# A change to a kernel

A Trainium2 kernel in raw Bass. Each change is traced through the code before it is run; then its result is given, and at the end why.

## The inputs

From the reference program:

~~~python
D_MODEL = 1024
BATCH = 1
SEQ = 512
DEPTH = 2
GRID_W = 64
CTX_LEN = 256
EPS = 1e-6
N_BRANCH = 4
BR_W = 512
CONV_K = 31
RET_HEADS = 4
RET_DIM = BR_W // RET_HEADS
MLSTM_HEADS = 4
MLSTM_DIM = BR_W // MLSTM_HEADS
MLSTM_CONV_K = 3
MLSTM_GATES = 4 * MLSTM_HEADS
ATTN_HEADS = 8
ATTN_KV_HEADS = 2
ATTN_DIM = BR_W // ATTN_HEADS
WINDOW = 128
BLOCK = 128
CHUNK = 128
ROPE_BASE = 10000.0
NEG_INIT = -1e30
PEER_HEADS = 8
PEER_KEYS = 128
PEER_EXPERTS = PEER_KEYS * PEER_KEYS
PEER_QDIM = 256
PEER_TOPK = 16
PEER_TOKENS = 128
CONV_IN = 2 * BR_W
RET_IN = 4 * BR_W
MLSTM_IN = 4 * BR_W + MLSTM_GATES
ATTN_IN = ATTN_HEADS * ATTN_DIM + 2 * ATTN_KV_HEADS * ATTN_DIM
GATE_IN = N_BRANCH * D_MODEL
IN_SPLITS = (CONV_IN, RET_IN, MLSTM_IN, ATTN_IN, GATE_IN)
P_IN = CONV_IN + RET_IN + MLSTM_IN + ATTN_IN + GATE_IN
kernel_name = "hybrid_gated_dit_peer_block"
~~~

The reference program's inputs, by name, type and shape:

~~~text
x: float32 [1, 512, 1024]
c: float32 [1, 1024]
ctx: float32 [1, 256, 1024]
c_ctx: float32 [1024]
mod_w: float32 [2, 1024, 6144]
mod_b: float32 [2, 6144]
norm1_g: float32 [2, 1024]
norm2_g: float32 [2, 1024]
w_in: float32 [2, 1024, 10000]
conv_w: float32 [2, 31, 512]
conv_b: float32 [2, 512]
conv_ln_g: float32 [2, 512]
conv_ln_b: float32 [2, 512]
ret_decay: float32 [2, 2, 4]
mlstm_conv_w: float32 [2, 3, 1024]
mlstm_conv_b: float32 [2, 1024]
mlstm_gate_b: float32 [2, 4, 4]
attn_sink: float32 [2, 8]
w_branch: float32 [2, 4, 512, 1024]
w_out: float32 [2, 1024, 1024]
peer_wq: float32 [2, 1024, 2048]
peer_keys: float32 [2, 2, 128, 128]
peer_u: float32 [2, 16384, 1024]
peer_v: float32 [2, 16384, 1024]
final_g: float32 [1024]
~~~

## The kernel

This version passes the check below. Parts that the changes do not touch are left out, as marked.

~~~python
# ... lines 1 to 5 stand in the diff
from concourse import mybir
P = 128
D = 1024
KD = D // P
CTX, LAT = 256, 512
TOK = CTX + LAT
NB = TOK // P
CB = CTX // P
DEPTH = 2
GRID_W = 64
BR = 512
BB = BR // P
NH = 4
TAPS = 31
AH, AD, AKV = 8, 64, 2
EPS = 1e-6
NEG = -1e30
HEADS, TOPK, KEYS = 8, 16, 128
EXPERTS = KEYS * KEYS
SLOTS = HEADS * TOPK
# ... lines 26 to 32 left out
W = 256
E1 = P + 1
RING = 4
COLS = 4
MOD_RING = 4
# ... lines 38 to 43 stand in the diff
F32 = mybir.dt.float32
U32 = mybir.dt.uint32
ALU = mybir.AluOpType
ACT = mybir.ActivationFunctionType
AX = mybir.AxisListType.X
# ... lines 49 to 54 left out
C0, L0 = Pass("c0", 0, 0, CTX, True), Pass("l0", 0, CTX, LAT, True)
C1, L1 = Pass("c1", 1, 0, CTX, False), Pass("l1", 1, CTX, LAT, True)
PASSES = (C0, L0, C1, L1)
def blocks_of(p):
    return list(range(p.t0 // P, (p.t0 + p.n) // P))
# ... lines 60 to 66 left out
    return [d for d in range(2) if p.t0 == 0 or c != (nb - 1 if d == 0 else 0)]
# ... lines 68 to 75 stand in the diff
    first: int
# ... lines 77 to 79 left out
def gather_tables():
    buffer, before = {}, {}
# ... lines 82 to 99 left out
CONST = {}
def const_table():
    parts, at = [], 0
# ... lines 103 to 105 left out
        CONST[name] = (at, a.shape[-1])
# ... lines 107 to 145 left out
ENG = ("tensor", "vector", "scalar")
# ... lines 147 to 156 left out
        self.sems, self.count, self.marks = {}, {}, {}
# ... lines 158 to 162 left out
    def done(self, ins, sem, step=None, by=1):
# ... lines 164 to 168 left out
    def at(self, *step):
        sem, value = self.known[step] if self.known else ("first_building", 1)
        return self.sem(sem), value
    def mark(self, step, sem):
        self.sem(sem)
        self.marks[step] = (sem, self.count[sem])
# ... lines 175 to 185 left out
def build(nc, ins, out, known):
    ctx = ExitStack()
    with ctx:
        fl = Flow(nc, ctx, known)
        at = fl.at
# ... lines 191 to 198 left out
        banks = [ctx.enter_context(nc.psum_tensor(f"bank{i}", [P, 512], F32)) for i in range(8)]
        CT, PR, SM = take(NCONST), take(NPAR), take(640)
# ... lines 201 to 204 left out
        GAP, YP, XS = take(W), take(D), take(D)
# ... lines 206 to 211 left out
        def const(name):
            at, n = CONST[name]
            return CT[:, at:at + n]
# ... lines 215 to 218 left out
        def small(n):
            a = SM[:, sm_at[0]:sm_at[0] + n]
            sm_at[0] += n
            assert sm_at[0] <= 640
            return a
        SIL = small(KD * 2)
        SC1, SH1 = small(2 * KD), small(2 * KD)
        LG, KDEC, CDEC, QDEC = small(8), small(8), small(8), small(8)
        SINK = small(AH)
# ... lines 228 to 234 stand in the diff
        BN = [small(2 * 6) for _ in range(2)]
        MV = [small(2 * 2) for _ in range(2)]
        DN = [[small(2) for _ in range(2)] for _ in range(2)]
        EPSC = small(1)
        ident = const("ident")
        def rows4(a, b):
            return a.rearrange("p (b t) -> p b t", b=b)
        def lay(base, *sizes):
            got, x = [], base
            for n in sizes:
                got.append(MA[:, x:x + n])
                x += n
            assert x <= MAN, (x, MAN)
            return got
        def HTk(p):
            return HT[:, 0:KD * p.n].rearrange("p (k t) -> p k t", k=KD)
# ... lines 251 to 258 stand in the diff
            return rows4(x, 2), rows4(xn, 2), sq
# ... lines 260 to 262 left out
        def ret_work(p, h):
            nb = p.n // P
            base = 2 * BB * LAT if p.out else 0
# ... lines 266 to 277 left out
        def mls_work(p):
            nb = p.n // P
            base = 3 * BB * LAT if p.out else 0
            k, v_, cols, m, c_, y, es, kw, yc, pad = lay(base, 2 * p.n, nb * 2 * E1, nb * 2 * P, p.n, 2 * 2 * 2 * E1, nb * W,
# ... lines 282 to 285 left out
            return dict(K=rows4(k, 2), Kf=k, V=v_.rearrange("p (t x e) -> p t x e", t=nb, x=2),
                        cols=cols.rearrange("p (t a r) -> p t a r", t=nb, a=2), m=m,
                        C=c_.rearrange("p (d s e) -> p d s e", d=2, s=2), y=rows4(y, nb), es=rows4(es, 2), kw=rows4(kw, 2),
# ... lines 289 to 296 stand in the diff
        ODD = MA[:, 0:4 * BB * LAT].rearrange("p (c f t) -> p c f t", c=16, f=2)
# ... lines 298 to 331 left out
        def w_view(a, k):
            return a.rearrange("(k p) n -> p k n", p=P)
        PLAN = []
        def plan(name, parts):
            PLAN.append((name, parts))
        def whole(src, k=KD):
            return [(lambda w: w[:, 0:k * W].rearrange("p (k n) -> p k n", k=k), src)]
        for l in range(DEPTH):
            for g in range(MOD_GROUPS):
# ... lines 341 to 344 left out
        for p in PASSES:
# ... lines 346 to 375 left out
            for f in range(len(halves_of(p))):
                for j in range(D // W):
                    for i in range(4):
                        plan(("gate", pn, f, j, i), cols(C_GATE + i * D + j * W))
                        plan(("branch", pn, f, j, i), whole(w_view(ins["w_branch"][l, i], BB)[:, :, j * W:(j + 1) * W], BB))
                for j in range(D // W):
                    plan(("out", pn, f, j), whole(w_view(ins["w_out"][l], KD)[:, :, j * W:(j + 1) * W]))
                for j in range(HEADS * 256 // W):
                    plan(("wq", pn, f, j), whole(w_view(ins["peer_wq"][l], KD)[:, :, j * W:(j + 1) * W]))
        SLOT = {name: n for n, (name, _) in enumerate(PLAN)}
# ... lines 386 to 402 left out
                    fl.mark(("end", self.name, self.stg), self.sem)
# ... lines 404 to 411 left out
            def step(self, *step):
                fl.count[self.sem] += 1
                if step:
                    fl.marks[step] = (self.sem, fl.count[self.sem])
                return fl.sem(self.sem), 1
            def latest(self, but=0):
                return fl.sem(self.sem), fl.count[self.sem] - but
        def side_by_side(win, main, side, steps, share, costs=None):
            each = known[("cost", win)] if known else []
            total, past, given = sum(each) or 1.0, 0.0, 0
            for n, cost in enumerate(main):
                if costs is not None:
                    costs.append(cost)
                past += each[n] if each else 0.0
                while given < min(steps, int(steps * past / (total * share))) if each else False:
                    next(side)
                    given += 1
            for _ in range(steps - given):
# ... lines 430 to 436 stand in the diff
        def _(eng):
            mn, pr = Thread(eng, "tensor"), Thread(eng, "tensor")
            mm = nc.tensor.matmul
            def turn(dst, src, eye):
                return nc.tensor.transpose(dst, src, eye)
            def bank(name):
                g = len(order)
                order.append(name)
                banks_of[name] = g % BANKS
# ... lines 446 to 451 stand in the diff
                return WRr[:, n % RING, 0:k * W].rearrange("p (k n) -> p k n", k=k)
# ... lines 453 to 479 left out
            def mod():
# ... lines 481 to 483 left out
                for l in range(DEPTH):
                    for g in range(MOD_GROUPS):
                        b = bank(("mod", l, g))
                        for half in range(KD // MOD_K):
# ... lines 488 to 490 left out
                            for k in range(half * MOD_K, (half + 1) * MOD_K):
                                for j in range(COLS):
                                    i = mm(b[32 * j:32 * j + 2, 0:W], SIL[:, 2 * k:2 * k + 2],
                                           w[:, k % MOD_K, j * W:(j + 1) * W], start=(k == 0), stop=(k == KD - 1),
                                           tile_position=(0, 32 * j))
                            i.then_inc(*mn.step())
                            used(name)
# ... lines 498 to 503 stand in the diff
                        b = bank(("xT", p.name, t, half))
                        eng.wait_ge(*at("xn", p.name, t))
                        for k in range(4):
                            kk = half * 4 + k
                            i = turn(b[:, k * P:(k + 1) * P], xn[:, x % 2, kk * P:(kk + 1) * P], ident)
                        i.then_inc(*mn.step("full", ("xT", p.name, t, half)))
                    yield 2.2
                yield 0.1
# ... lines 512 to 693 left out
            def attn(p):
# ... lines 695 to 709 left out
                for h in range(2):
                    for m in range(2):
                        yield from columns("aq", p, h, m)
# ... lines 713 to 768 stand in the diff
                for j in range(D // W):
# ... lines 770 to 875 left out
                fl.mark(("end", "tensor", call.name), pr.sem)
            def mixer(p):
                yield from norm(p)
                yield from normed(p)
            def normed(p):
                if p.out:
                    yield from conv(p)
                    yield from alternate(conv_tail(p), ret(p, 0))
                else:
                    yield from ret(p, 0)
                yield from ret_scan(p, 0)
                yield from ret(p, 1)
                yield from ret_scan(p, 1)
                yield from alternate(rows(p), mls(p, 0))
                yield from mls_scan(p, 0)
                yield from mls(p, 1)
                yield from mls_scan(p, 1)
                yield from attn(p)
                if p.out:
                    yield from tail(p, 0)
# ... lines 896 to 909 left out
            side, costs = peer(PL0), []
            side_by_side("t0", tail(L0, 1), side, ROUTE + SLOTS, 1.0, costs)
            fl.marks[("cost", "t0")] = costs
# ... lines 913 to 927 stand in the diff
            fl.marks[("cost", "t1")] = costs
            for _ in side:
# ... lines 930 to 933 left out
        def _(eng):
# ... lines 935 to 941 left out
                v.tensor_tensor(raw, b[:, 0:p.n], const(sin), ALU.mult).then_inc(*mn.step("read", (tag + "_rot", p.name, m)))
                eng.wait_ge(*mn.latest())
                v.tensor_tensor(dst, dst, raw, ALU.add).then_inc(*mn.step(tag + "_roped", p.name, m))
            def mod():
# ... lines 946 to 948 left out
                for l in range(DEPTH):
                    for g in range(MOD_GROUPS):
                        eng.wait_ge(*at("full", ("mod", l, g)))
                        b = bank_of(("mod", l, g))
                        for j in range(COLS):
                            v.tensor_tensor(mod_rows(MR, j, l)[:, g, :], b[32 * j:32 * j + 2, 0:W], mod_rows(MB, j, l)[:, g, :],
                                            ALU.add).then_inc(*mn.step("read", ("mod", l, g)))
                    fl.mark(("mod_rows", l), mn.sem)
# ... lines 957 to 962 stand in the diff
                    for s in range(2):
                        v.scalar_tensor_tensor(SC1[:, s * KD:(s + 1) * KD], SC1[:, s * KD:(s + 1) * KD], 1.0,
                                               par("n1g"), ALU.add, ALU.mult).then_inc(*mn.step())
# ... lines 966 to 972 left out
                for x in range(nb + 1):
# ... lines 974 to 982 left out
                        v.tensor_scalar(xn[:, x % 2, :], norm_rows(p, x), RSB[:, t:t + 1], None, ALU.mult).then_inc(*mn.step("xn", pn, t))
                    if x:
# ... lines 985 to 987 left out
                        for k in range(4):
                            kk = 4 + k
                            v.tensor_scalar(HTk(p)[:, kk, (x - 1) * P:x * P], b[:, k * P:(k + 1) * P],
                                            SC1[:, s * KD + kk:s * KD + kk + 1], SH1[:, s * KD + kk:s * KD + kk + 1],
                                            ALU.mult, ALU.add).then_inc(*mn.step("read", ("xT", pn, t, 1)))
                    yield 0
            def conv(p):
# ... lines 995 to 1003 stand in the diff
                for h in range(2):
# ... lines 1005 to 1043 left out
                    v.tensor_tensor(y[:, m, :], y[:, m, :], b[:, 0:p.n], ALU.subtract).then_inc(*mn.step("read", ("conv", "mean", pn)))
# ... lines 1045 to 1154 left out
                        fl.mark(("read", ("rB", pn, h, c)), mn.sem)
# ... lines 1156 to 1181 left out
                v.tensor_scalar(F_[0:64, :], b[64:128, 0:p.n], GB[64:128, 1:2], None, ALU.add).then_inc(*mn.step("read", ("mgate", pn)))
# ... lines 1183 to 1324 left out
                            fl.mark(("read", ("mAB", pn, h, d, c, x)), mn.sem)
# ... lines 1326 to 1355 left out
            def attn(p):
# ... lines 1357 to 1367 left out
                for h in range(2):
# ... lines 1369 to 1371 left out
                    if p.t0:
                        for m in range(2):
                            rope("aq", p, 2 * h + m, "cosA", "sinA", A["raw"][:, m, :], aq[:, 2 * h + m, :])
# ... lines 1375 to 1437 stand in the diff
                pn = p.name
                n = 0
                for j in range(D // W):
                    for i_ in range(4):
                        for m in range(2):
                            yield 0
                            eng.wait_ge(*at("gsig", pn, f, j, i_, m))
                            eng.wait_ge(*at("full", ("branch", pn, f, j, i_, m)))
# ... lines 1446 to 1449 left out
                                v.tensor_tensor(acc, b[:, 0:W], g, ALU.mult).then_inc(*mn.step("read", ("branch", pn, f, j, i_, m)))
                            else:
                                eng.wait_ge(*mn.latest())
                                v.tensor_tensor(PRD, b[:, 0:W], g, ALU.mult).then_inc(*mn.step("read", ("branch", pn, f, j, i_, m)))
# ... lines 1454 to 1476 left out
                        v.tensor_tensor(TMP[:, j % 2, :], b[:, 0:W], GA[:, j, :], ALU.mult).then_inc(*mn.step("read", ("out", pn, j, t)))
# ... lines 1478 to 1568 left out
                fl.mark(("read", ("idxT", it)), r.sem)
# ... lines 1570 to 1666 left out
                fl.mark(("end", "vector", call.name), pr.sem)
            def mixer(p):
                yield from norm(p)
                yield from normed(p)
            def normed(p):
                if p.out:
                    yield from conv(p)
                    yield from alternate(conv_tail(p), ret(p, 0))
                else:
                    yield from ret(p, 0)
                yield from ret_scan(p, 0)
                yield from ret(p, 1)
                yield from ret_scan(p, 1)
                yield from alternate(rows(p), mls(p, 0))
                yield from mls_scan(p, 0)
                yield from mls(p, 1)
                yield from mls_scan(p, 1)
                yield from attn(p)
                if p.out:
                    yield from tail(p, 0)
# ... lines 1687 to 1694 left out
            side = peer(PC0)
            side_by_side("l0", mixer(L0), side, ROUTE + 3 * SLOTS, 0.9)
            for _ in side:
                pass
            pr.part("peer1")
# ... lines 1700 to 1713 stand in the diff
            for _ in side:
# ... lines 1715 to 1729 left out
        def _(eng):
# ... lines 1731 to 1739 left out
                eng.wait_ge(*mn.latest())
# ... lines 1741 to 1747 stand in the diff
                    eng.wait_ge(*at("rabs", l))
                    act(T8[1], T8[0], ACT.Exp, scale=-1.0).then_inc(*mn.step())
                    eng.wait_ge(*mn.latest())
                    act(T8[2], T8[1], ACT.Ln, bias=1.0).then_inc(*mn.step("rln", l))
                    eng.wait_ge(*at("lg", l))
                    for d in range(2):
                        act(KDEC[:, 4 * d:4 * d + 4], LG[:, 4 * d:4 * d + 4], ACT.Exp,
                            scale=const("coldown" if d == 0 else "colup")).then_inc(*mn.step())
# ... lines 1756 to 1758 left out
                for x in range(nb + 1):
# ... lines 1760 to 1765 left out
                    if x:
# ... lines 1767 to 1770 left out
                        for k in range(4):
                            act(HTk(p)[:, k, (x - 1) * P:x * P], b[:, k * P:(k + 1) * P], ACT.Identity,
                                bias=SH1[:, s * KD + k:s * KD + k + 1], scale=SC1[:, s * KD + k:s * KD + k + 1])\
                                .then_inc(*mn.step("read", ("xT", pn, t, 0)))
                    yield 0
# ... lines 1776 to 1784 stand in the diff
                        for m in range(2):
# ... lines 1786 to 1792 left out
                                fl.mark(("read", (tag, pn, 2 * h + m)), mn.sem)
# ... lines 1794 to 1807 left out
                fl.mark(("read", ("conv", "var", pn)), mn.sem)
# ... lines 1809 to 1836 left out
                            fl.mark(("read", (tag, pn, c)), mn.sem)
# ... lines 1838 to 1847 left out
                        fl.mark(("read", ("rg", pn, 2 * h + m)), mn.sem)
# ... lines 1849 to 1871 left out
                        fl.mark(("read", ("rS", pn, h, c)), mn.sem)
# ... lines 1873 to 1889 left out
                        fl.mark(("read", ("rA", pn, h, c)), mn.sem)
# ... lines 1891 to 1899 left out
                        fl.mark(("read", ("ryT", pn, h, c)), mn.sem)
# ... lines 1901 to 1931 left out
                    fl.mark(("read", (tag, pn, c)), mn.sem)
# ... lines 1933 to 1956 left out
                        fl.mark(("read", ("mo", pn, 2 * h + m)), mn.sem)
# ... lines 1958 to 2014 left out
            def attn(p):
# ... lines 2016 to 2024 left out
                fl.mark(("read", ("ak", pn, 0)), mn.sem)
# ... lines 2026 to 2042 left out
                for h in range(2):
                    for m in range(2):
# ... lines 2045 to 2050 left out
                        act(dst, bank_of(("aq", pn, c))[:, 0:p.n], ACT.Copy).then_inc(*mn.step("aq_raw", pn, c))
                        fl.mark(("read", ("aq", pn, c)), mn.sem)
                        yield 0
                    if p.t0:
                        for m in range(2):
# ... lines 2056 to 2088 stand in the diff
                        eng.sem_inc(*mn.step())
# ... lines 2090 to 2105 left out
                            fl.mark(("read", ("gate", pn, f, j, i_, m)), mn.sem)
# ... lines 2107 to 2156 left out
                        fl.mark(("read", ("score", pn, t, g)), mn.sem)
# ... lines 2158 to 2170 left out
            def peer(call):
# ... lines 2172 to 2184 left out
                    fl.mark(("read", ("wT", it)), pr.sem)
# ... lines 2186 to 2196 left out
                def x_in(it):
# ... lines 2198 to 2205 stand in the diff
                    t = call.blocks[it - call.first]
# ... lines 2207 to 2241 left out
                fl.mark(("end", "scalar", call.name), pr.sem)
            def mixer(p):
                yield from norm(p)
                yield from normed(p)
            def normed(p):
                if p.out:
                    yield from conv(p)
                    yield from alternate(conv_tail(p), ret(p, 0))
                else:
                    yield from ret(p, 0)
                yield from ret_scan(p, 0)
                yield from ret(p, 1)
                yield from ret_scan(p, 1)
                yield from alternate(rows(p), mls(p, 0))
                yield from mls_scan(p, 0)
                yield from mls(p, 1)
                yield from mls_scan(p, 1)
                yield from attn(p)
                if p.out:
                    yield from tail(p, 0)
# ... lines 2262 to 2269 left out
            side = peer(PC0)
# ... lines 2271 to 2273 left out
            pr.part("peer1")
# ... lines 2275 to 2288 stand in the diff
            for _ in side:
# ... lines 2290 to 2352 left out
        def _(eng):
# ... lines 2354 to 2358 left out
            def before(p):
                return STAGES[STAGES.index(("norm", p.name)) - 1]
# ... lines 2361 to 2376 left out
            def x_source(l, t):
                if l:
# ... lines 2379 to 2387 stand in the diff
                    if p.l:
                        eng.wait_ge(*at("x_stored", t))
                    if x >= 2:
                        eng.wait_ge(*at("xn", p.name, t - 2))
                    dma(norm_rows(p, x), x_source(p.l, t), f"x_in{x % 2}", ("x_in", p.name, t))
            def out_rows(p, f):
                for e in ENG:
                    eng.wait_ge(*at("end", e, ("merge0" if f == 0 else "query0", p.name)))
# ... lines 2396 to 2424 left out
            eng.wait_ge(*at("end", "tensor", "peer2"))
# ... lines 2426 to 2440 left out
def program(nc, ins, out, known):
    scratch = {"x_rows": nc.dram_tensor("x_rows", (NB, P, D), F32).ap(),
               "h2_rows": nc.dram_tensor("h2_rows", (10, P, D), F32).ap(),
               "score_rows": nc.dram_tensor("score_rows", (10, P, NSCORE), F32).ap(),
               "ret_state": nc.dram_tensor("ret_state", (DEPTH, 2, 2, P, W), F32).ap(),
               "mls_state": nc.dram_tensor("mls_state", (DEPTH, 2, 2, P, 2 * E1), F32).ap(),
               "attn_kv": nc.dram_tensor("attn_kv", (DEPTH, P, 2 * CTX), F32).ap(),
               "mod_rows": nc.dram_tensor("mod_rows", (DEPTH, 2, 6 * D), F32).ap()}
# ... lines 2449 to 2471 left out
    for _ in range(2):
        nc = bacc.Bacc("TRN2", target_bir_lowering=False, num_devices=1)
        ins = {k: nc.dram_tensor(f"in_{k}", a.shape, F32, kind="ExternalInput").ap() for k, a in arrays.items()}
# ... lines 2475 to 2478 left out
~~~

## The check

Each version is built for the chip and then run in the instruction-level simulator with its race detector on. The run must end, and the outputs must be finite and agree with the reference within bounds. A version can fail by a data race, a semaphore race, a deadlock, NaN or inf, wrong values, a read of memory that it has not written, or a refusal by the build. The simulator fills memory that was never written with NaN and refuses most reads of bytes that still belong to an earlier tile.

## Change 1, to the kernel above

~~~diff
--- before.py
+++ after.py
@@ -1,5 +1,4 @@
 from contextlib import ExitStack
-from itertools import islice
 from typing import NamedTuple
 import numpy as np
 import concourse.bass as bass
@@ -38,6 +37,7 @@
 MOD_K = KD // 2
 MOD_GROUPS = 6 * D // W // COLS
 BANKS = 5
+PROBS_BANKS = (5, 6, 7)
 IDX_RING = 3
 TAIL_UNITS = 15
 ROWS_LATER = 8
@@ -68,8 +68,9 @@
 def chunk_at(p, d, n):
     nb = p.n // P
     return n if d == 0 else nb - 1 - n
-def local_blocks(t):
-    return [] if t < CB else [j for j in (t - 1, t, t + 1) if CB <= j < NB]
+def key_blocks(t):
+    beside = [] if t < CB else [j for j in (t - 1, t + 1) if CB <= j < NB]
+    return (beside + [t, 0, 1], beside) if t >= CB else ([0, 1], beside)
 class Call(NamedTuple):
     name: str
     l: int
@@ -228,7 +229,7 @@
         GB = small(2)
         SSQ, RSQ, RSB = small(NB), small(NB), small(NB)
         T8 = [small(8) for _ in range(3)]
-        AW = [small(8) for _ in range(6)]
+        AW = [small(4) for _ in range(4)]
         KEYT = small(2 * KEYS)
         M0 = small(8)
         DCY = small(8 * 4)
@@ -251,8 +252,6 @@
         def YS(p, i):
             return MA[:, i * BB * LAT:i * BB * LAT + BB * p.n].rearrange("p (b t) -> p b t", b=BB)
         def norm_rows(p, x):
-            if p is L0:
-                return (YP, XS)[x % 2]
             return norm_work()[0][:, x % 2, :]
         def norm_work():
             x, xn, sq = lay(0, 2 * D, 2 * D, D)
@@ -289,8 +288,10 @@
                         yc=rows4(yc, 2), pad=rows4(pad, 2), gw=rows4(gw, KD), a=rows[0], f=rows[1], b=rows[2], wp=rows[3], g=rows4(k, 2))
         def attn_work(p):
             base = 4 * BB * LAT if p.out else 0
-            k, v_, s_, pt, y = lay(base, TOK, NB * P, 2 * 5 * P, 2 * 5 * P, 2 * BR)
-            return dict(K=k, V=rows4(v_, NB), raw=rows4(s_[:, 0:2 * p.n], 2), S=rows4(s_, 2), PT=rows4(pt, 2), Y=rows4(y, 2))
+            k, v_, s_, pt, dg = lay(base, TOK, NB * P, 2 * 2 * (5 * P + 1), 2 * 5 * P, 2 * 2 * P)
+            return dict(K=k, Kb=rows4(k, NB), V=rows4(v_, NB), raw=rows4(s_[:, 0:2 * p.n], 2),
+                        S=s_.rearrange("p (s g n) -> p s g n", s=2, g=2), PT=pt.rearrange("p (g j i) -> p g j i", g=2, j=5),
+                        diag=dg.rearrange("p (s g i) -> p s g i", s=2, g=2))
         ACC, H2, XO = lay(4 * BB * LAT, KD * W, 2 * D, 2 * D)
         ACC, H2, XO = rows4(ACC, KD), rows4(H2, 2), rows4(XO, 2)
         GS, PRD = H2[:, 0, 0:3 * W].rearrange("p (b t) -> p b t", b=3), H2[:, 0, 3 * W:4 * W]
@@ -430,7 +431,7 @@
                 next(side)
         block = ctx.enter_context(nc.Block())
         banks_of = {} if known is None else known["banks"]
-        order = []
+        order, probs_order = [], []
         def bank_of(name):
             return banks[banks_of[name]]
         @block.tensor
@@ -446,6 +447,15 @@
                 if g >= BANKS:
                     eng.wait_ge(*at("read", order[g - BANKS]))
                 return banks[g % BANKS]
+            def probs_bank(p, name):
+                if p is L0:
+                    return bank(name)
+                g = len(probs_order)
+                probs_order.append(name)
+                banks_of[name] = PROBS_BANKS[g % len(PROBS_BANKS)]
+                if g >= len(PROBS_BANKS):
+                    eng.wait_ge(*at("read", probs_order[g - len(PROBS_BANKS)]))
+                return banks[banks_of[name]]
             def weight(name, k=KD):
                 n = SLOT[name]
                 eng.wait_ge(*at("loaded", name))
@@ -498,6 +508,8 @@
                         fl.mark(("full", ("mod", l, g)), mn.sem)
             def norm(p):
                 mn.stage(("norm", p.name))
+                if p is L1:
+                    eng.wait_ge(*at("end", "vector", "peer1"))
                 _, xn, _ = norm_work()
                 for x, t in enumerate(blocks_of(p)):
                     for half in range(2):
@@ -713,56 +725,76 @@
                     if p.t0:
                         for m in range(2):
                             yield rotate("aq", p, 2 * h + m, "permA", A["raw"][:, m, :])
-                seq = [(t, h) for t in blocks_of(p) for h in range(AH)]
-                def probs_back(t, h):
-                    local = local_blocks(t)
-                    eng.wait_ge(*at("ap", pn, t, h))
-                    for part, js in (("apl", list(range(len(local)))), ("apc", [len(local), len(local) + 1])):
-                        if js:
-                            b = bank((part, pn, t, h))
-                            for x, j in enumerate(js):
-                                i = turn(b[:, x * P:(x + 1) * P], A["S"][:, h % 2, j * P:(j + 1) * P], ident)
-                            i.then_inc(*mn.step("full", (part, pn, t, h)))
-                def values(t, h):
-                    kb = local_blocks(t) + [0, 1]
-                    b = bank(("ay", pn, t, h))
-                    eng.wait_ge(*at("apt", pn, t, h))
-                    if len(kb) > 2:
-                        eng.wait_ge(*at("apl_moved", pn, t, h))
-                    g = h // 4
-                    for x, j in enumerate(kb):
-                        i = mm(b[:, 0:AD], A["PT"][:, h % 2, x * P:(x + 1) * P], A["V"][:, j, g * AD:(g + 1) * AD],
-                               start=(x == 0), stop=(x == len(kb) - 1))
-                    i.then_inc(*mn.step("full", ("ay", pn, t, h)))
-                    if h == AH - 1:
-                        b = bank(("ayT", pn, t))
-                        eng.wait_ge(*at("ayn", pn, t))
-                        for m in range(BB):
-                            i = turn(b[:, m * P:(m + 1) * P], A["Y"][:, t % 2, m * P:(m + 1) * P], ident)
-                        i.then_inc(*mn.step("full", ("ayT", pn, t)))
+                seq = [(t, f) for t in blocks_of(p) for f in range(AH // AKV)]
+                def scores(x, t, f):
+                    kb, beside = key_blocks(t)
+                    eng.wait_ge(*at("aq_ready", pn))
+                    ba = [bank(("as", pn, t, f, g)) for g in range(AKV)]
+                    bc = bank(("asc", pn, t, f)) if len(kb) > 4 else None
+                    q = [aq[g * AD:(g + 1) * AD, f, t * P - p.t0:(t + 1) * P - p.t0] for g in range(AKV)]
+                    Kb = [A["Kb"][g * AD:(g + 1) * AD] for g in range(AKV)]
+                    kc = CTX // P - 1
+                    if bc is not None:
+                        mm(bc[:, 0:P], q[0], Kb[0][:, kc, :], start=True, stop=True)
+                    n = len(beside)
+                    if n:
+                        for g in range(AKV):
+                            mm(ba[g][:, 0:n * P], q[g], Kb[g][:, beside[0]:beside[-1] + 1:2, :], start=True, stop=True)
+                        for g in range(AKV):
+                            mm(ba[g][:, n * P:(n + 1) * P], q[g], Kb[g][:, t, :], start=True, stop=True)
+                        n += 1
+                    m = min(4 - n, 2)
+                    for g in range(AKV):
+                        i = mm(ba[g][:, n * P:(n + m) * P], q[g], Kb[g][:, 0:m, :], start=True, stop=True)
+                    i.then_inc(*mn.step("full", ("as", pn, t, f, 1)))
+                    fl.mark(("full", ("as", pn, t, f, 0)), mn.sem)
+                    if bc is not None:
+                        mm(bc[:, P:2 * P], q[1], Kb[1][:, kc, :], start=True, stop=True)\
+                            .then_inc(*mn.step("full", ("asc", pn, t, f)))
+                def probs_back(x, t, f):
+                    kb, _ = key_blocks(t)
+                    s = x % 2
+                    eng.wait_ge(*at("adiag", pn, t, f))
+                    if len(kb) == 2:
+                        b = probs_bank(p, ("ap", pn, t, f, 0))
+                        for g in range(AKV):
+                            for y in range(2):
+                                i = mm(b[:, (2 * g + y) * P:(2 * g + y + 1) * P], A["S"][:, s, g, y * P:(y + 1) * P],
+                                       A["diag"][:, s, g, :], start=True, stop=True)
+                        i.then_inc(*mn.step("full", ("ap", pn, t, f, 0)))
+                        return
+                    for g in range(AKV):
+                        b = probs_bank(p, ("ap", pn, t, f, g))
+                        for y in range(4):
+                            i = mm(b[:, y * P:(y + 1) * P], A["S"][:, s, g, y * P:(y + 1) * P], A["diag"][:, s, g, :],
+                                   start=True, stop=True)
+                        i.then_inc(*mn.step("full", ("ap", pn, t, f, g)))
+                    if len(kb) > 4:
+                        b = probs_bank(p, ("ap", pn, t, f, 2))
+                        for g in range(AKV):
+                            i = mm(b[:, g * P:(g + 1) * P], A["S"][:, s, g, 4 * P:5 * P], A["diag"][:, s, g, :],
+                                   start=True, stop=True)
+                        i.then_inc(*mn.step("full", ("ap", pn, t, f, 2)))
+                def values(t, f):
+                    kb, _ = key_blocks(t)
+                    b = bank(("ay", pn, t, f))
+                    eng.wait_ge(*at("apt", pn, t, f))
+                    for y, j in enumerate(kb):
+                        for g in range(AKV):
+                            i = mm(b[g * AD:(g + 1) * AD, 0:P], A["V"][:, j, g * AD:(g + 1) * AD], A["PT"][:, g, y, :],
+                                   start=(y == 0), stop=(y == len(kb) - 1), tile_position=(0, g * AD))
+                    i.then_inc(*mn.step("full", ("ay", pn, t, f)))
                 if p.t0:
                     eng.wait_ge(*at("attn_in", p.l))
-                for x_ in range(len(seq) + 2):
-                    if x_ < len(seq):
-                        t, h = seq[x_]
-                        local = local_blocks(t)
-                        g, fb = h // 4, h % 4
-                        lo = g * AD
-                        q = aq[lo:lo + AD, fb, t * P - p.t0:(t + 1) * P - p.t0]
-                        eng.wait_ge(*at("aq_ready", pn))
-                        if local:
-                            b = bank(("aloc", pn, t, h))
-                            i = mm(b[:, 0:P * len(local)], q, A["K"][lo:lo + AD, local[0] * P:(local[-1] + 1) * P],
-                                   start=True, stop=True)
-                            i.then_inc(*mn.step("full", ("aloc", pn, t, h)))
-                        b = bank(("actx", pn, t, h))
-                        i = mm(b[:, 0:CTX], q, A["K"][lo:lo + AD, 0:CTX], start=True, stop=True)
-                        i.then_inc(*mn.step("full", ("actx", pn, t, h)))
-                    if 1 <= x_ <= len(seq):
-                        probs_back(*seq[x_ - 1])
-                    if x_ >= 2:
-                        values(*seq[x_ - 2])
-                    yield 4.7 if p.t0 else 2.4
+                for x in range(len(seq) + 2):
+                    if x < len(seq):
+                        scores(x, *seq[x])
+                    if x >= 2:
+                        values(*seq[x - 2])
+                    if 1 <= x <= len(seq):
+                        probs_back(x - 1, *seq[x - 1])
+                        fl.mark(("probs_back", pn) + seq[x - 1], mn.sem)
+                    yield 5.2 if p.t0 else 2.6
             def merge(p, f):
                 mn.stage((f"merge{f}", p.name))
                 pn, half = p.name, slice(f * W, (f + 1) * W)
@@ -913,15 +945,10 @@
             costs = []
             side_by_side("c1", mixer(C1), side, 3 * SLOTS, 1.0, costs)
             fl.marks[("cost", "c1")] = costs
-            normal, costs = norm(L1), []
-            side_by_side("n1", islice(normal, 3), side, SLOTS, 1.0, costs)
-            fl.marks[("cost", "n1")] = costs
             for _ in side:
                 pass
             pr.part("peer2")
-            for _ in normal:
-                pass
-            for _ in normed(L1):
+            for _ in mixer(L1):
                 pass
             side, costs = peer(PL1), []
             side_by_side("t1", tail(L1, 1), side, ROUTE + SLOTS, 1.0, costs)
@@ -957,6 +984,8 @@
             def norm(p):
                 mn.stage(("norm", p.name))
                 l, pn = p.l, p.name
+                if p is L1:
+                    eng.wait_ge(*at("end", "tensor", "peer1"))
                 xn = norm_work()[1]
                 if p.t0 == 0:
                     eng.wait_ge(*at("layer", l))
@@ -995,9 +1024,6 @@
                 mn.stage(("conv", p.name))
                 pn = p.name
                 cp, sg, _, _ = conv_work(p)
-                if p is L1:
-                    eng.wait_ge(*at("end", "tensor", "peer1"))
-                    eng.wait_ge(*at("end", "vector", "peer1"))
                 v.memset(cp, 0.0).then_inc(*mn.step())
                 eng.wait_ge(*mn.latest())
                 o = TAPS // 2
@@ -1375,63 +1401,52 @@
                             yield 0
                 if p.t0:
                     fl.mark(("aq_ready", pn), mn.sem)
-                MX, NM, SE, DN_, RC, SUM = AW
-                seq = [(t, h) for t in blocks_of(p) for h in range(AH)]
-                def scaled(x, t, h):
-                    local = local_blocks(t)
-                    nl = len(local) * P
-                    S = A["S"][:, h % 2, :]
+                MX, NM, RC, SUM = AW
+                seq = [(t, f) for t in blocks_of(p) for f in range(AH // AKV)]
+                sink = SINK.rearrange("p (g f) -> p g f", g=AKV)
+                def scaled(x, t, f):
+                    kb, beside = key_blocks(t)
+                    nl, n = len(beside) * P, len(kb) * P
+                    S = A["S"][:, x % 2]
                     if x >= 2:
-                        eng.wait_ge(*at("aexp", pn, *seq[x - 2]))
-                        eng.wait_ge(*at("full", ("apc", pn, *seq[x - 2])))
-                    if local:
-                        eng.wait_ge(*at("full", ("aloc", pn, t, h)))
-                        b = bank_of(("aloc", pn, t, h))
-                        for y, j in enumerate(local):
-                            o = slice(y * P, (y + 1) * P)
-                            if j == t:
-                                i = v.tensor_scalar(S[:, o], b[:, o], AD ** -0.5, None, ALU.mult)
-                            else:
-                                mask = const("maskprev" if j < t else "masknext")
-                                i = v.scalar_tensor_tensor(S[:, o], b[:, o], AD ** -0.5, mask, ALU.mult, ALU.add)
-                            i.then_inc(*mn.step())
-                        fl.mark(("read", ("aloc", pn, t, h)), mn.sem)
-                    eng.wait_ge(*at("full", ("actx", pn, t, h)))
-                    b = bank_of(("actx", pn, t, h))
-                    v.tensor_scalar(S[:, nl:nl + CTX], b[:, 0:CTX], AD ** -0.5, None, ALU.mult)\
-                        .then_inc(*mn.step("read", ("actx", pn, t, h)))
+                        eng.wait_ge(*at("probs_back", pn, *seq[x - 2]))
+                    elif p.t0:
+                        eng.wait_ge(*at("aq_ready", pn))
+                    v.tensor_copy(S[:, :, n:n + 1], sink[:, :, f:f + 1]).then_inc(*mn.step())
+                    for g in range(AKV):
+                        eng.wait_ge(*at("full", ("as", pn, t, f, g)))
+                        b = bank_of(("as", pn, t, f, g))
+                        if nl:
+                            at_, _ = CONST["maskprev" if beside[0] < t else "masknext"]
+                            v.scalar_tensor_tensor(S[:, g, 0:nl], b[:, 0:nl], AD ** -0.5, CT[:, at_:at_ + nl], ALU.mult, ALU.add)\
+                                .then_inc(*mn.step())
+                        m = min(n, 4 * P)
+                        v.tensor_scalar(S[:, g, nl:m], b[:, nl:m], AD ** -0.5, None, ALU.mult)\
+                            .then_inc(*mn.step("read", ("as", pn, t, f, g)))
+                    if len(kb) > 4:
+                        eng.wait_ge(*at("full", ("asc", pn, t, f)))
+                        b = bank_of(("asc", pn, t, f))
+                        v.tensor_scalar(S[:, :, 4 * P:5 * P], b[:, 0:2 * P].rearrange("p (g i) -> p g i", g=2), AD ** -0.5, None,
+                                        ALU.mult).then_inc(*mn.step("read", ("asc", pn, t, f)))
+                def inverse(x, t, f):
+                    c = slice(2 * (x % 2), 2 * (x % 2) + 2)
+                    eng.wait_ge(*at("aexp", pn, t, f))
+                    v.reciprocal(RC[:, c], SUM[:, c]).then_inc(*mn.step("arc", pn, t, f))
+                def largest(x, t, f):
+                    c = slice(2 * (x % 2), 2 * (x % 2) + 2)
+                    n = len(key_blocks(t)[0]) * P
+                    eng.wait_ge(*at("scaled", pn, t, f))
+                    v.tensor_reduce(MX[:, c], A["S"][:, x % 2, :, 0:n + 1], AX, ALU.max).then_inc(*mn.step())
                     eng.wait_ge(*mn.latest())
-                    v.tensor_reduce(MX[:, h:h + 1], S[:, 0:nl + CTX], AX, ALU.max).then_inc(*mn.step())
-                    eng.wait_ge(*mn.latest())
-                    v.tensor_scalar(NM[:, h:h + 1], MX[:, h:h + 1], SINK[:, h:h + 1], -1.0, ALU.max, ALU.mult)\
-                        .then_inc(*mn.step("anm", pn, t, h))
-                def moved(t, h):
-                    nl = len(local_blocks(t)) * P
-                    eng.wait_ge(*at("full", ("apc", pn, t, h)))
-                    b = bank_of(("apc", pn, t, h))
-                    v.tensor_copy(A["PT"][:, h % 2, nl:nl + CTX], b[:, 0:CTX]).then_inc(*mn.step("read", ("apc", pn, t, h)))
-                    fl.mark(("apt", pn, t, h), mn.sem)
-                def divided(t, h):
-                    eng.wait_ge(*at("aexp", pn, t, h))
-                    v.tensor_tensor(DN_[:, h:h + 1], SUM[:, h:h + 1], SE[:, h:h + 1], ALU.add).then_inc(*mn.step())
-                    eng.wait_ge(*mn.latest())
-                    v.reciprocal(RC[:, h:h + 1], DN_[:, h:h + 1]).then_inc(*mn.step())
-                    eng.wait_ge(*mn.latest())
-                    if h == 0 and t - 2 in blocks_of(p):
-                        eng.wait_ge(*at("full", ("ayT", pn, t - 2)))
-                    eng.wait_ge(*at("full", ("ay", pn, t, h)))
-                    b = bank_of(("ay", pn, t, h))
-                    v.tensor_scalar(A["Y"][:, t % 2, h * AD:(h + 1) * AD], b[:, 0:AD], RC[:, h:h + 1], None, ALU.mult)\
-                        .then_inc(*mn.step("read", ("ay", pn, t, h)))
-                    if h == AH - 1:
-                        fl.mark(("ayn", pn, t), mn.sem)
+                    v.tensor_scalar(NM[:, c], MX[:, c], -1.0, None, ALU.mult).then_inc(*mn.step("anm", pn, t, f))
                 for x in range(len(seq) + 2):
                     if x < len(seq):
                         scaled(x, *seq[x])
+                        fl.mark(("scaled", pn) + seq[x], mn.sem)
                     if 1 <= x <= len(seq):
-                        moved(*seq[x - 1])
-                    if x >= 2:
-                        divided(*seq[x - 2])
+                        inverse(x - 1, *seq[x - 1])
+                    if x < len(seq):
+                        largest(x, *seq[x])
                     yield 0
             def merge(p, f):
                 mn.stage((f"merge{f}", p.name))
@@ -1700,14 +1715,10 @@
             side = peer(PL0)
             side_by_side("t0", tail(L0, 1), side, ROUTE + SLOTS, 1.0)
             side_by_side("c1", mixer(C1), side, 3 * SLOTS, 1.0)
-            normal = norm(L1)
-            side_by_side("n1", islice(normal, 3), side, SLOTS, 1.0)
             for _ in side:
                 pass
             pr.part("peer2")
-            for _ in normal:
-                pass
-            for _ in normed(L1):
+            for _ in mixer(L1):
                 pass
             side = peer(PL1)
             side_by_side("t1", tail(L1, 1), side, ROUTE + SLOTS, 1.0)
@@ -1741,7 +1752,8 @@
             def norm(p):
                 mn.stage(("norm", p.name))
                 if p is L1:
-                    pass
+                    eng.wait_ge(*at("end", "tensor", "peer1"))
+                    eng.wait_ge(*at("end", "vector", "peer1"))
                 pn, nb, s, l = p.name, p.n // P, 0 if p.t0 else 1, p.l
                 sq = norm_work()[2]
                 if p.t0 == 0:
@@ -1776,9 +1788,6 @@
             def conv(p):
                 mn.stage(("conv", p.name))
                 pn = p.name
-                if p is L1:
-                    eng.wait_ge(*at("end", "tensor", "peer1"))
-                    eng.wait_ge(*at("end", "vector", "peer1"))
                 _, sg, _, _ = conv_work(p)
                 for h in range(2):
                     for tag in ("conv_g", "conv_a"):
@@ -2056,33 +2065,53 @@
                             yield 0
                 if p.t0 == 0:
                     fl.mark(("aq_ready", pn), mn.sem)
-                seq = [(t, h) for t in blocks_of(p) for h in range(AH)]
-                MX, NM, SE, DN_, RC, SUM = AW
+                seq = [(t, f) for t in blocks_of(p) for f in range(AH // AKV)]
+                MX, NM, RC, SUM = AW
+                def moved(x, t, f):
+                    kb, _ = key_blocks(t)
+                    if x:
+                        eng.wait_ge(*at("full", ("ay", pn) + seq[x - 1]))
+                    if len(kb) == 2:
+                        eng.wait_ge(*at("full", ("ap", pn, t, f, 0)))
+                        b = bank_of(("ap", pn, t, f, 0))
+                        act(A["PT"][:, :, 0:2, :], b[:, :].rearrange("p (g j i) -> p g j i", g=AKV, j=2), ACT.Copy)\
+                            .then_inc(*mn.step("read", ("ap", pn, t, f, 0)))
+                    else:
+                        for g in range(AKV):
+                            eng.wait_ge(*at("full", ("ap", pn, t, f, g)))
+                            b = bank_of(("ap", pn, t, f, g))
+                            act(A["PT"][:, g, 0:4, :], b[:, :].rearrange("p (j i) -> p j i", j=4), ACT.Copy)\
+                                .then_inc(*mn.step("read", ("ap", pn, t, f, g)))
+                        if len(kb) > 4:
+                            eng.wait_ge(*at("full", ("ap", pn, t, f, 2)))
+                            b = bank_of(("ap", pn, t, f, 2))
+                            act(A["PT"][:, :, 4, :], b[:, 0:2 * P].rearrange("p (g i) -> p g i", g=AKV), ACT.Copy)\
+                                .then_inc(*mn.step("read", ("ap", pn, t, f, 2)))
+                    fl.mark(("apt", pn, t, f), mn.sem)
                 for x in range(len(seq) + 2):
+                    if x >= 2:
+                        moved(x - 2, *seq[x - 2])
+                    if 1 <= x <= len(seq):
+                        t, f = seq[x - 1]
+                        s = (x - 1) % 2
+                        eng.wait_ge(*at("arc", pn, t, f))
+                        for g in range(AKV):
+                            act(A["diag"][:, s, g, :], ident, ACT.Copy, scale=RC[:, 2 * s + g:2 * s + g + 1]).then_inc(*mn.step())
+                        fl.mark(("adiag", pn, t, f), mn.sem)
+                    if x >= 2:
+                        t, f = seq[x - 2]
+                        eng.wait_ge(*at("full", ("ay", pn, t, f)))
+                        b = bank_of(("ay", pn, t, f))
+                        act(aq[:, f, t * P - p.t0:(t + 1) * P - p.t0], b[:, 0:P], ACT.Copy).then_inc(*mn.step("read", ("ay", pn, t, f)))
                     if x < len(seq):
-                        t, h = seq[x]
-                        n = len(local_blocks(t)) * P + CTX
-                        eng.wait_ge(*at("anm", pn, t, h))
-                        act(A["S"][:, h % 2, 0:n], A["S"][:, h % 2, 0:n], ACT.Exp, bias=NM[:, h:h + 1],
-                            accum_out=SUM[:, h:h + 1]).then_inc(*mn.step("ap", pn, t, h))
-                        act(SE[:, h:h + 1], SINK[:, h:h + 1], ACT.Exp, bias=NM[:, h:h + 1]).then_inc(*mn.step("aexp", pn, t, h))
-                    if 1 <= x <= len(seq):
-                        t, h = seq[x - 1]
-                        nl = len(local_blocks(t)) * P
-                        if nl:
-                            if x >= 3:
-                                eng.wait_ge(*at("full", ("ay", pn) + seq[x - 3]))
-                            eng.wait_ge(*at("full", ("apl", pn, t, h)))
-                            b = bank_of(("apl", pn, t, h))
-                            act(A["PT"][:, h % 2, 0:nl], b[:, 0:nl], ACT.Copy).then_inc(*mn.step("apl_moved", pn, t, h))
-                            fl.mark(("read", ("apl", pn, t, h)), mn.sem)
-                    if x >= 2 and seq[x - 2][1] == AH - 1:
-                        t = seq[x - 2][0]
-                        eng.wait_ge(*at("full", ("ayT", pn, t)))
-                        b = bank_of(("ayT", pn, t))
-                        o = t * P - p.t0
-                        act(aq[:, :, o:o + P], b[:, :].rearrange("p (m i) -> p m i", m=BB), ACT.Copy)\
-                            .then_inc(*mn.step("read", ("ayT", pn, t)))
+                        t, f = seq[x]
+                        s, n = x % 2, len(key_blocks(seq[x][0])[0]) * P
+                        eng.wait_ge(*at("anm", pn, t, f))
+                        for g in range(AKV):
+                            c = slice(2 * s + g, 2 * s + g + 1)
+                            act(A["S"][:, s, g, 0:n + 1], A["S"][:, s, g, 0:n + 1], ACT.Exp, bias=NM[:, c], accum_out=SUM[:, c])\
+                                .then_inc(*mn.step())
+                        fl.mark(("aexp", pn, t, f), mn.sem)
                     if p.t0 == 0 and x == len(seq) + 1:
                         eng.wait_ge(*at("attn_kept", p.l))
                         eng.wait_ge(*mn.latest())
@@ -2198,8 +2227,6 @@
                     t = call.blocks[it - call.first]
                     if it > 0:
                         eng.wait_ge(*at("x_stored", it - 1))
-                    else:
-                        eng.wait_ge(*at("xn", "l0", NB - 1))
                     for j in range(COLS):
                         dma(XS[32 * j:32 * j + 32, :].rearrange("p (g c) -> p g c", g=4), quarters(t, j), "xs_in", ("xs_in", it))
                 def x_out(it):
@@ -2275,14 +2302,10 @@
             side = peer(PL0)
             side_by_side("t0", tail(L0, 1), side, ROUTE + SLOTS, 1.0)
             side_by_side("c1", mixer(C1), side, 3 * SLOTS, 1.0)
-            normal = norm(L1)
-            side_by_side("n1", islice(normal, 3), side, SLOTS, 1.0)
             for _ in side:
                 pass
             pr.part("peer2")
-            for _ in normal:
-                pass
-            for _ in normed(L1):
+            for _ in mixer(L1):
                 pass
             side = peer(PL1)
             side_by_side("t1", tail(L1, 1), side, ROUTE + SLOTS, 1.0)
@@ -2379,9 +2402,11 @@
                     return xd[t]
                 return ins["ctx"][0, t * P:(t + 1) * P, :] if t < CB else ins["x"][0, t * P - CTX:(t + 1) * P - CTX, :]
             def rows_in(p):
-                if p is not L0:
-                    for e in ENG:
-                        eng.wait_ge(*at("end", e, before(p)))
+                for e in ENG:
+                    eng.wait_ge(*at("end", e, before(p)))
+                if p is L1:
+                    eng.wait_ge(*at("end", "tensor", "peer1"))
+                    eng.wait_ge(*at("end", "vector", "peer1"))
                 if p.t0 == 0:
                     layer_vectors(p.l)
                 for x, t in enumerate(blocks_of(p)):
~~~

### Trace

**Step 1. The hunks in order.**
- `islice` import dropped; `PROBS_BANKS = (5, 6, 7)` added.
- `local_blocks` becomes `key_blocks`: key order is neighbours, own block, context 0, context 1.
- `AW` shrinks from six 8-column tiles to four 4-column tiles.
- `norm_rows`: L0 rows move from `YP`/`XS` to the `MA` region.
- `attn_work`: `S` becomes 2x2x641, `PT` is [2,5,128], `diag` is new, `Y` is gone.
- Tensor: `probs_bank` added; a `peer1` wait in `norm`; attention rewritten over pairs (t, f), both KV groups at once.
- Tensor, vector and scalar streams: the `n1` interleave is gone and `mixer(L1)` runs after `peer1`.
- - Vector: `norm` wait added, two conv waits removed; `scaled` is rewritten, `inverse` and `largest` are new.
- - Scalar: the same wait move; `moved` and the diagonal are new, the output copy and exp are rewritten.
- `x_in` loses its `xn` wait; `rows_in` gains waits for L0 and L1.

**Step 2. Space.** The new attention layout takes 768 + 768 + 2564 + 1280 + 512 = 5892 columns above base 8192, so 14084. The existing `lay(4 * BB * LAT, KD * W, 2 * D, 2 * D)` ends at 8192 + 2048 + 2048 + 2048 = 14336, under the same assert. It fits. `raw` needs 1024 of the 2564 columns of `s_`.

**Step 3. The removed `XS` wait.** It protected L0 norm rows held in `XS`. Those rows now live in `MA`, and `rows_in(L0)` waits for the previous stage's end on all three engines. Nothing of L0's norm remains in `XS`, so the wait has no object. For L1 the removed conv waits reappear earlier, in `norm` and `rows_in`. `peer1` precedes `mixer(L1)` on each queue, so these waits have earlier producers on the printed lines.

**Step 4. Key blocks and scores.** At t=0, kb=[0,1], n=0, m=2: columns 0:256. At t=2, beside=[3], kb=[3,2,0,1]: neighbour at 0:128, own at 128:256, m=2 fills 256:512. At t=3, beside=[2,4]; the step-2 slice 2:5:2 gives blocks 2 and 4, own goes at 256:384, m=1 puts context 0 at 384:512, and context 1 goes to `bc`. At t=5, beside=[4]. These agree with `values`, which walks `kb` in order. For nl=256 the mask read needs `masknext` directly after `maskprev`; the table's order is left out. The three-dimensional moving operand against a flat output also depends on unprinted builder behaviour.

**Step 5. Row tiles in `bc`.** `q[0]` sits on partitions 0-63 and `q[1]` on 64-127, both writing bank `bc`. Could they collide? The Trainium skill's PSUM page says different row tiles in one bank × quadrant may collide when concurrent. With `bc` present, six matmuls to other banks stand between the two writes, and the TensorE page has matmuls start and complete in program order. The last of the six uses q[1]'s own row group, so q[0]'s `bc` write has finished before that stream ends.

**Step 6. Ring of five in L0.** For five-key blocks a middle step takes as0, as1, asc, ay, ap0, ap1, ap2. as0(x) waits for the read of asc(x-1), done in `scaled(x-1)`. as1 waits for the previous step's ay, read in scalar iteration x-1. asc waits for ap0 of item x-2, read by `moved(x-2)` at iteration x, whose ay(x-3) was already issued. ay and ap0 wait for ap1 and ap2 of the same item. ap1 and ap2 wait for as0(x), as1(x), which `scaled(x)` reads after `probs_back(x-2)`. No cycle appears.

**Step 7. Banks 5-7.** In C0 the last `values` waits on `apt`, so scalar has read every probs bank before later tensor work; the same closes L1 before `peer2`. C1 runs beside `peer(PL0)`, and whether its attention stops before the queries is in left-out lines. It has `out=False`, so no attention output is needed, but the return is not printed.

**Step 8. Slot reuse.** `S[x%2]` is rewritten after `probs_back` of item x-2. `diag(x)` follows `moved(x-2)` on scalar, which waited for the ap matmuls that read the old slot. `PT` is rewritten only after `full ay` of the previous item. `RC(x)` is rewritten after `aexp(x)`, which follows the diagonal of item x-2 on the scalar queue. `SUM(x)` is rewritten after `anm(x)`, and vector has issued `inverse(x-2)` before that. These close.

**Step 9. Softmax.** Column n of S holds the sink, `SINK` viewed as (g f), so head 4g+f. Exp over n+1 columns gives the whole denominator in `SUM`. The product S^T @ diag gives p[i,j]*rc[i] at [j,i]. `values` then produces [d, i] on partitions g*64..g*64+63. The two groups share a bank but occupy different quadrants, so their start flags stay independent. The arithmetic of each head is sound.

**Step 10. Where does each head's result land?** Old code wrote `A["Y"][:, t % 2, h * AD:(h + 1) * AD]`, transposed block m from columns m*128, and copied it into `aq[:, m, ...]`. Head h ended in block h//2, partitions (h%2)*64 onward. New code writes `aq[:, f, ...]` from `b[:, 0:P]`: head 4g+f ends in block f, partitions g*64 onward. By hand:
- head 0: old block 0 low, new block 0 low.
- head 1: old block 0 high, new block 1 low.
- head 4: old block 2 low, new block 0 high.
- head 7: block 3 high in both.

Six heads of eight move. The old code's head number is fixed by `g, fb = h // 4, h % 4` and `SINK[:, h:h + 1]`, the same head the new code names 4g+f.

**Step 11. Does the reader follow?** The branch weight is still `w_view(ins["w_branch"][l, i], BB)`, with `"(k p) n -> p k n"`: block k, partition p meets row 128k+p for all four i. That line is unchanged, as is the merge matmul in the left-out part. No hunk permutes rows of branch 3, and any host-side order that suited the old layout cannot suit the new one. Head 4's output in block 0 high multiplies the rows that previously met head 1. Values stay finite, and every byte is written and ordered.

**Step 12. Weighing.** The head permutation occurs on every schedule, in C0, L0 and L1. The mask adjacency, the C1 return and the operand shape are only possibilities on unseen lines. The attention branch feeds the residual in both layers, so a mismatch beyond the bounds is expected, unless its contribution is small enough to hide. The forecast is a run that ends with wrong finite values.

Verdict before the run: it gives wrong values (chance of passing: 13 in 100).

### Result

The version failed with a data race.

~~~text
PsumBankConflict: PSUM bank conflict (core 0): PE WRITE(bank3) and the earlier PE WRITE(bank3) both use PSUM bank 3, partitions 0-31, and nothing orders them: the earlier instruction is PE instruction #3110 and engine PE is only synchronized with PE instructions through #3093. PSUM collision: two Tensor Engine matmuls from different row tiles (stationary operands at SBUF partitions 0 and 64, tiling mode 64x128) write the same PSUM bank quadrant (partitions 0-127 and 0-127) without ordering. The PE array runs different row tiles of one tiling mode concurrently; on trn2 this is NRT error 1004 (PSUM_COLLISION) at 4 or more fp32 columns per matmul and silently wrong sums at 1-2 columns.
Prior Instruction I-4247 :  PE Matmult wait:S[l0_scalar]>=241 out=[dt.float32@bank3_set:[[512, 128], [1, 128]]] in=[dt.float32@arena_set+46924:[[53100, 64], [1, 128]], dt.float32@arena_set+44876:[[53100, 64], [1, 128]]] start_tensor_calc=True stop_tensor_calc=True tile_size=(64, 128) tile_position=(0, 0) 
Current Instruction I-4254 :  PE Matmult out=[dt.float32@bank3_set+128:[[512, 128], [1, 128]]] in=[dt.float32@arena_set+3445324:[[53100, 64], [1, 128]], dt.float32@arena_set+3443276:[[53100, 64], [1, 128]]] start_tensor_calc=True stop_tensor_calc=True tile_size=(64, 128) tile_position=(64, 0)  update:S[l0_tensor]++1
~~~

## Trying a fix

The message names two PE writes of bank3: I-4247, tile_position (0, 0), columns 0:128, and I-4254, tile_position (64, 0), columns 128:256. They are the two `bc` matmuls of a five-key block in `scores`, which the change added. `q[0]` starts at partition 0, `q[1]` at 64. Six matmuls stand between them, but no wait: PE is synchronized only through #3093, before #3110. Step 5 took queue order as enough; row tiles run concurrently. A PE wait on completion cures it without another bank; each `ba[g]` has one row tile.

Steps 10 and 11 hold and name a second fault: block f, half g carries head 4g+f, but branch rows stay natural. Permuting the weight rows is chosen because natural placement would overwrite queries still needed. Branch 3 being attention is likely.

~~~diff
--- before.py
+++ after.py
@@ -379,5 +379,11 @@
                     for i in range(4):
                         plan(("gate", pn, f, j, i), cols(C_GATE + i * D + j * W))
-                        plan(("branch", pn, f, j, i), whole(w_view(ins["w_branch"][l, i], BB)[:, :, j * W:(j + 1) * W], BB))
+                        if i < 3:
+                            plan(("branch", pn, f, j, i), whole(w_view(ins["w_branch"][l, i], BB)[:, :, j * W:(j + 1) * W], BB))
+                        else:
+                            plan(("branch", pn, f, j, i),
+                                 [(lambda w, g=g: w[g * AD:(g + 1) * AD, 0:BB * W].rearrange("p (k n) -> p k n", k=BB),
+                                   ins["w_branch"][l, i, g * BB * AD:(g + 1) * BB * AD, j * W:(j + 1) * W]
+                                   .rearrange("(k p) n -> p k n", p=AD)) for g in range(AKV)])
                 for j in range(D // W):
                     plan(("out", pn, f, j), whole(w_view(ins["w_out"][l], KD)[:, :, j * W:(j + 1) * W]))
@@ -750,4 +756,5 @@
                     fl.mark(("full", ("as", pn, t, f, 0)), mn.sem)
                     if bc is not None:
+                        eng.wait_ge(*mn.latest())
                         mm(bc[:, P:2 * P], q[1], Kb[1][:, kc, :], start=True, stop=True)\
                             .then_inc(*mn.step("full", ("asc", pn, t, f)))
~~~

The wait counts the increment of the last `ba[1]` matmul, issued after the first `bc` write; TensorE completes matmuls in order, so both row tiles are apart, and no other engine can block it. Block f, partition 64g+d now meets weight row 256g+64f+d, which is head 4g+f. The risks are the left-out loader, which must count two parts under one name, the branch number, and the unprinted order of the two masks. Chance of passing: 66 in 100.

The patched version passed the check.

The run confirms that the race is gone and that the loader takes two parts; it was not run on a chip. No run tested the branch hunk alone. That branch 3 is attention rests on left-out lines; the passing values agree with it. `mn.latest()` also waits for the six matmuls between. "would overwrite queries still needed" is false: `scores(x, ...)` precedes `values(*seq[x - 2])`, and the scalar's output copy waits for full `ay`.

## Why change 1 failed

The deciding rule is in the message and on the Trainium skill's PSUM page: different row tiles of one tiling mode must not write one bank and quadrant at the same time, disjoint columns included, and software must synchronize them. Before the change `aloc` and `actx` each took one matmul per bank, and a bank was taken again after its read.

The second fault, which no run showed, breaks the rule that the block and partition of a head's result must meet that head's weight rows. Before the change `Y` and its transposes kept both in one order.

Harm on a chip is unclear (not run). An actual overlap raises error 1004, but three later matmuls of row tile 0 stand between the two writes, and the TensorE page describes starts and ends in program order. The overlap may never occur, but no wait in the code orders the two writes.

The trace in hindsight. Step 5 went wrong. It found the exact pair, counted the six matmuls correctly, then closed with "q[0]'s `bc` write has finished before that stream ends". It assumed that program order replaces a wait across row tiles. No `wait_ge` on a completion stands between the two `bc` lines: that showed the pair unordered.

Step 11's "every byte is written and ordered" is false for the same pair, and step 12's forecast of a run that ends missed the race.

Apart from that clause, steps 10 and 11 describe a second fault that follows from the code, though no run shows it, since the race was reported first. The patched version lacks it: its weight parts put row g*256 + f*64 + p at block f, partition g*64 + p, which is head 4g+f.

Step 6 agrees with the message: `asc` waits for a scalar read.

To carry over. When matmuls from different row tiles of one tiling mode (here operands that start at partitions 0 and 64) are made to write the same PSUM bank and quadrant, look for a wait before the second write on a completion increment that covers the first, even if they use disjoint columns and other matmuls stand between them.
